# A change to a kernel

A Trainium2 kernel in raw Bass. Each change is traced through the code before it is run; then its result is given, and at the end why.

## The inputs

From the reference program:

~~~python
D_MODEL = 1024
BATCH = 1
SEQ = 256
DEPTH = 1
GRID_W = 64
CTX_LEN = 256
RET_HEADS = 4
RET_QK_DIM = 256
RET_V_DIM = 512
RET_QK_W = RET_HEADS * RET_QK_DIM
RET_V_W = RET_HEADS * RET_V_DIM
RET_CHUNK = 128
CONV_W = D_MODEL
CONV_K = 3
N_BRANCH = 2
N_GROUPS = 4
EXPERTS_PER_GROUP = 8
N_EXPERTS = N_GROUPS * EXPERTS_PER_GROUP
EXPERT_HIDDEN = 512
TOP_K_IN_GROUP = 2
ROPE_BASE = 10000.0
NORM_EPS = 1e-6
GN_EPS = 1e-5
OFF_Q = 0
OFF_K = OFF_Q + RET_QK_W
OFF_V = OFF_K + RET_QK_W
OFF_G = OFF_V + RET_V_W
OFF_CB = OFF_G + RET_V_W
OFF_CC = OFF_CB + CONV_W
OFF_CH = OFF_CC + CONV_W
OFF_GATE = OFF_CH + CONV_W
PROJ_W = OFF_GATE + N_BRANCH * D_MODEL
kernel_name = "hybrid_retention_shortconv_hmoe_dit"
_drawn_inputs = setup_inputs
def setup_inputs(seed: int = 0) -> dict:
    key = jax.random.key(seed)
    ks = jax.random.split(key, 24)
    nrm = jax.random.normal
    f32 = jnp.float32
    base_decay = -(5.0 + jnp.arange(RET_HEADS, dtype=f32)) * np.float32(np.log(2.0))
    return {
        'x': nrm(ks[0], (BATCH, SEQ, D_MODEL), f32),
        'c': nrm(ks[1], (BATCH, D_MODEL), f32),
        'ctx': nrm(ks[2], (BATCH, CTX_LEN, D_MODEL), f32),
        'c_ctx': nrm(ks[3], (D_MODEL,), f32),
        'w_mod': nrm(ks[4], (DEPTH, D_MODEL, 6 * D_MODEL), f32) * (0.5 * D_MODEL ** -0.5),
        'b_mod': nrm(ks[5], (DEPTH, 6 * D_MODEL), f32) * 0.02,
        'norm1_w': 1.0 + 0.02 * nrm(ks[6], (DEPTH, D_MODEL), f32),
        'norm2_w': 1.0 + 0.02 * nrm(ks[7], (DEPTH, D_MODEL), f32),
        'w_in': nrm(ks[8], (DEPTH, D_MODEL, PROJ_W), f32) * D_MODEL ** -0.5,
        'ret_log_decay': base_decay[None, None, :] + 0.1 * nrm(ks[9], (DEPTH, 2, RET_HEADS), f32),
        'ret_gn_w': 1.0 + 0.02 * nrm(ks[10], (DEPTH, RET_V_W), f32),
        'w_ret_o': nrm(ks[11], (DEPTH, RET_V_W, D_MODEL), f32) * RET_V_W ** -0.5,
        'conv_w': nrm(ks[12], (DEPTH, CONV_K, CONV_W), f32) * CONV_K ** -0.5,
        'w_conv_o': nrm(ks[13], (DEPTH, CONV_W, D_MODEL), f32) * CONV_W ** -0.5,
        'w_out': nrm(ks[14], (DEPTH, D_MODEL, D_MODEL), f32) * D_MODEL ** -0.5,
        'router_group_w': nrm(ks[15], (DEPTH, D_MODEL, N_GROUPS), f32) * D_MODEL ** -0.5,
        'router_group_b': 0.01 * nrm(ks[16], (DEPTH, N_GROUPS), f32),
        'router_expert_w': nrm(ks[17], (DEPTH, D_MODEL, N_EXPERTS), f32) * D_MODEL ** -0.5,
        'router_expert_b': 0.01 * nrm(ks[18], (DEPTH, N_EXPERTS), f32),
        'expert_w13': nrm(ks[19], (DEPTH, N_EXPERTS, D_MODEL, 2 * EXPERT_HIDDEN), f32) * D_MODEL ** -0.5,
        'expert_w2': nrm(ks[20], (DEPTH, N_EXPERTS, EXPERT_HIDDEN, D_MODEL), f32) * EXPERT_HIDDEN ** -0.5,
        'final_norm_w': 1.0 + 0.02 * nrm(ks[21], (D_MODEL,), f32),
    }
def setup_inputs(seed=0):
    import zlib
    import numpy as np
    out = dict(_drawn_inputs(seed))
    spreads = {}
    factors = {'norm1_w': 5.032,
     'norm2_w': 18.278,
     'ret_gn_w': 64.0,
     'router_group_b': 64.0,
     'router_expert_b': 64.0,
     'final_norm_w': 7.457}
    for name, (base, spread) in spreads.items():
        noise = np.random.default_rng([zlib.crc32(name.encode()), seed]).standard_normal(out[name].shape)
        drawn = base * np.exp(spread * noise) if base else spread * noise
        out[name] = jnp.asarray(drawn.astype(out[name].dtype))
    for name, factor in factors.items():
        out[name] = (out[name] * factor).astype(out[name].dtype)
    return out
~~~

## The kernel

This version passes the check below. Parts that the changes do not touch are left out, as marked.

~~~python
from contextlib import ExitStack
import numpy as np
import concourse.bass as bass
from concourse import mybir
F32 = mybir.dt.float32
F32R = mybir.dt.float32r
I32 = mybir.dt.int32
ACT = mybir.ActivationFunctionType
ALU = mybir.AluOpType
AX = mybir.AxisListType
P = 128
D = 1024
T = 256
# ... lines 14 to 17 left out
KT = D // P
NE = 32
NG = 4
# ... lines 21 to 24 left out
GN_EPS = 1e-5
BIG = 3.0e38
W_Q, W_K, W_V, W_G, W_CB, W_CC, W_CH, W_GATE = 0, 2, 4, 8, 12, 14, 16, 18
RAW = 3
HL = 2
# ... lines 30 to 50 stand in the diff
    return STEPS.index(step) + 1
def act_count(step):
    return sum(s[0] in ACT_KINDS for s in STEPS[:STEPS.index(step) + 1])
def dve_count(step):
    return sum(s[0] in DVE_KINDS for s in STEPS[:STEPS.index(step) + 1])
def block_kernel(nc, x, c, ctx_in, c_ctx, w_mod, b_mod, norm1_w, norm2_w, w_in, ret_log_decay, ret_gn_w,
                 w_ret_o, conv_w, w_conv_o, w_out, router_group_w, router_group_b, router_expert_w,
                 router_expert_b, expert_w13, expert_w2, final_norm_w, consts, out):
    stack = ExitStack()
    with stack:
        def sem(name):
            return stack.enter_context(nc.semaphore(name))
        BASE = -(-nc.sbuf_base // 64) * 64
        def at(name, kib, shape, dt=F32):
            return nc.alloc_sbuf_tensor_at(name, shape, dt, offset=BASE + int(kib * 1024))
# ... lines 66 to 72 left out
        xtok = at("xtok", 128, [P, 4, D])
# ... lines 74 to 82 left out
        att = at("att", 172, [P, 4, T])
        yn = at("yn", 172, [P, 2, DV])
        g_sb = at("g_sb", 176, [P, 4, T])
        yth = at("yth", 180, [P, 4, T], F32R)
        ytl = at("ytl", 184, [P, 4, T], F32R)
# ... lines 88 to 94 stand in the diff
        xres = at("xres", 120, [P, 2, D])
        hx2 = at("hx2", 120, [P, 2, D])
        hx2T = at("hx2T", 160, [P, KT, T])
        shift2 = at("shift2", 168, [P, D])
        scale2 = at("scale2", 176, [P, D])
        norm2 = at("norm2", 180, [P, D])
# ... lines 101 to 112 left out
        finw = at("finw", 194, [P, D])
        gate2 = at("gate2", 198, [P, D])
        small_at = [204.0]
        def small(name, shape, dt=F32):
            n = 1
            for s in shape[1:]:
                n *= s
            t = at(name, small_at[0], shape, dt)
            small_at[0] += -(-n * 4 // 32) * 32 / 1024
            return t
        ident = small("ident", [P, P])
        tri = at("tri", 193, [P, P])
        ones = at("ones", 193.5, [P, P])
        slot_no = small("slot_no", [P, P])
        vrow = at("vrow", 202, [64, P])
        cols = small("cols", [P, 64])
# ... lines 129 to 134 stand in the diff
        lgt = small("lgt", [P, 4, 8])
        stat = small("stat", [P, 4])
        gst = small("gst", [P, 2, 6])
        gmv = small("gmv", [P, 2, 2])
        grs = small("grs", [P, 2])
        cw = small("cw", [P, 2])
        ident2 = small("ident2", [P, CAP])
        desc = small("desc", [P, 8])
        eps = small("eps", [P, 2])
        rmax = small("rmax", [P, 2])
        rounds_i = small("rounds_i", [1, 1], I32)
        rw = at("rw", 172, [P, KT, NG + NE])
        rbias = at("rbias", 174, [P, NG + NE])
        lg = at("lg", 174.25, [P, 2, NG + NE])
        rt = at("rt", 174.75, [P, 2, 96])
        mask = at("mask", 175.5, [P, 2, NE])
        ps = stack.enter_context(nc.psum_tensor("ps", [P, 8, 512], F32))
        landed = [sem(f"landed{i}") for i in range(RAW)]
        hi_done, lo_done, chunk_done = sem("hi_done"), sem("lo_done"), sem("chunk_done")
        pe_step, act_step, dve_step = sem("pe_step"), sem("act_step"), sem("dve_step")
# ... lines 155 to 160 stand in the diff
        darg_ready, decay_ready = sem("darg_ready"), sem("decay_ready")
        gvar_ready, groot_ready = sem("gvar_ready"), sem("groot_ready")
        prod_ready, prod_hi = sem("prod_ready"), sem("prod_hi")
        gates_ready, hx2_ready, logit_ready, exp_ready = (
            sem(n) for n in ("gates_ready", "hx2_ready", "logit_ready", "exp_ready"))
        am_ready = sem("am_ready")
        routed, out_done = sem("routed"), sem("out_done")
        p_ready, pw_ready, g_full, x_hi, x_lo = (sem(n) for n in ("p_ready", "pw_ready", "g_full", "x_hi", "x_lo"))
        h_full, hs_ready, t_full, sa_ready, act_ready = (
            sem(n) for n in ("h_full", "hs_ready", "t_full", "sa_ready", "act_ready"))
        pt_full, sel_ready, cw_ready, y_full, y_hi, y_lo, s_done = (
            sem(n) for n in ("pt_full", "sel_ready", "cw_ready", "y_full", "y_hi", "y_lo", "s_done"))
        fin_ready = sem("fin_ready")
# ... lines 174 to 198 left out
        class Chain:
            def __init__(self, eng, s):
                self.eng, self.s, self.n = eng, s, 0
            def link(self, ins):
                self.n += 1
                ins.then_inc(self.s, 1)
                self.eng.wait_ge(self.s, self.n)
        def split_hi(eng, raw_slot, lands, part_slot):
            eng.wait_ge(landed[raw_slot], lands)
            for half in range(2):
                k = slice(4 * half, 4 * half + 4)
                eng.activation(hi[part_slot][:, k, :], raw[raw_slot][:, k, :], ACT.Copy).then_inc(hi_done, 1)
# ... lines 211 to 216 left out
        def mixer_slot_free(eng, j):
            if j >= HL:
                eng.wait_ge(pe_step, pe_count(CHUNKS[j - HL]))
# ... lines 220 to 233 left out
        def expert_slot_free(eng, r, place):
            m = number(r, place) - C0
            if isinstance(m, int) and m < HLB:
                eng.wait_ge(pe_step, pe_count(CHUNKS[C0 - 2 + min(m, 1)]))
# ... lines 238 to 249 left out
        def _(sp):
            sp.dma_start(vrow[0:8, :], c[0].rearrange("(k p) -> k p", p=P)).then_inc(in_landed["vecs"], 16)
            sp.dma_start(vrow[8:16, :], c_ctx.rearrange("(k p) -> k p", p=P)).then_inc(in_landed["vecs"], 16)
            sp.dma_start(vrow[16:24, :], norm1_w[0].rearrange("(k p) -> k p", p=P)).then_inc(in_landed["vecs"], 16)
            sp.dma_start(vrow[24:40, :], ret_gn_w[0].rearrange("(k p) -> k p", p=P)).then_inc(in_landed["vecs"], 16)
            sp.dma_start(vrow[40:64, :], conv_w[0].rearrange("t (k p) -> (t k) p", p=P)).then_inc(in_landed["vecs"], 16)
            sp.dma_start(xtok[:, 0:2, :], x[0].rearrange("(b p) n -> p b n", p=P)).then_inc(in_landed["x"], 16)
            sp.dma_start(xtok[:, 2:4, :], ctx_in[0].rearrange("(b p) n -> p b n", p=P)).then_inc(in_landed["ctx"], 16)
            for j, (kind, n) in enumerate(CHUNKS):
                if j >= RAW:
                    sp.wait_ge(lo_done, 2 * (j - RAW) + 2)
                wide_chunk, src = chunk_source(kind, n)
                dst = wide(raw[j % RAW]) if wide_chunk else raw[j % RAW][:, :, :]
                sp.dma_start(dst, src).then_inc(landed[j % RAW], 16)
            def load(r, place, src):
# ... lines 265 to 267 left out
                sp.dma_start(wide(raw[slot]) if wide_chunk else raw[slot][:, :, :], src).then_inc(landed[slot], 16)
# ... lines 269 to 293 left out
        def _(pool):
            for n, (tile, shape) in enumerate(CONSTS):
                dst = {"ident": ident, "rope": rope, "dist": dist, "slot_no": slot_no, "ident2": ident2, "desc": desc}.get(tile)
                if dst is None:
                    continue
                lo_col = CONST_AT[tile]
                src = consts[:, lo_col:lo_col + shape]
                flat = dst[:] if len(dst.shape) == 2 else dst[:].rearrange(
# ... lines 302 to 330 stand in the diff
            def after(act=None, dve=None):
                if act is not None:
                    pe.wait_ge(act_step, act_count(act))
                if dve is not None:
                    pe.wait_ge(dve_step, dve_count(dve))
# ... lines 336 to 341 left out
            def features_out(wh, wl, banks, operands, rows=8, tiles=4):
                for f in range(tiles):
                    col = slice(f * P, (f + 1) * P)
                    for o, (xh, xl, where) in enumerate(operands):
                        dst = banks(f, o)
                        for k in range(rows):
                            pe.matmul(dst, wh[:, k, col], xh[:, k, :], start=(k == 0), stop=False)
                            pe.matmul(dst, wh[:, k, col], xl[:, k, :], start=False, stop=False)
                            last = pe.matmul(dst, wl[:, k, col], xh[:, k, :], start=False, stop=(k == rows - 1))
                return last
            def tokens_out(dst, stat_h, stat_l, wh, wl):
                for k in range(8):
                    pe.matmul(dst, stat_h(k), wh[:, k, :], start=(k == 0), stop=False)
                    pe.matmul(dst, stat_l(k), wh[:, k, :], start=False, stop=False)
                    last = pe.matmul(dst, stat_h(k), wl[:, k, :], start=False, stop=(k == 7))
# ... lines 357 to 359 left out
            for step in STEPS:
                kind, j = step
                if kind == "TV":
                    pe.wait_ge(in_landed["consts"], 16 * 7)
                    pe.wait_ge(in_landed["vecs"], 16 * 5)
                    last = pe.transpose(ps[:, 5, 0:64], vrow[:, :], ident[0:64, 0:64])
                elif kind == "XT":
                    if j == 0:
                        pe.wait_ge(xn_ready, 4)
                    if j == 1:
                        after(dve=("TV", 0))
                    if j == 2:
                        after(act=("XT", 0), dve=("XT", 0))
                    for k in ((0, 1, 2, 3), (4, 5), (6, 7))[j]:
                        for t in range(4):
                            last = pe.transpose(ps[:, k % 6, t * P:(t + 1) * P], xtok[:, t, k * P:(k + 1) * P], ident[:, :])
                elif kind == "M":
# ... lines 377 to 388 stand in the diff
                elif kind == "MC":
                    after(act=("M", j))
                    if j >= 1:
                        after(dve=("MC", j - 1))
                    pe.wait_ge(brow_landed[j % 2], 16 * (j // 2 + 1))
# ... lines 394 to 413 stand in the diff
                    wh, wl = next_chunk()
                    if j == 1:
                        after(dve=("RO", 1))
                    last = features_out(wh, wl, half_banks(4), [(hxh, hxl, 0)])
# ... lines 418 to 424 stand in the diff
                        last = tokens_out(ps[:, t, :], lambda k: sh[:, k, b * P:(b + 1) * P],
                                          lambda k: sl[:, k, b * P:(b + 1) * P], wh, wl)
                elif kind == "S":
                    after(act=("K", j // 2), dve=("Q", j // 2))
                    if j >= 1:
                        after(dve=("RO", j - 1))
# ... lines 431 to 435 left out
                elif kind == "G":
                    wh, wl = next_chunk()
                    if j >= 1:
                        after(dve=("RO", j - 1))
                    last = features_out(wh, wl, half_banks(6), [(hxh, hxl, 0)])
                elif kind == "PV":
                    after(act=("V", j), dve=("S", j))
# ... lines 443 to 446 left out
                elif kind == "T":
                    after(act=("G", j), dve=("PV", j))
                    for e in range(4):
                        for b in range(2):
                            last = pe.transpose(ps[:, 6 + e // 2, T * (e % 2) + b * P:T * (e % 2) + (b + 1) * P],
                                                yn[:, b, e * P:(e + 1) * P], ident[:, :])
# ... lines 453 to 459 stand in the diff
                    last = features_out(wide(wh), wide(wl), half_banks(4), [(yth, ytl, 0)], rows=4, tiles=8)
                elif kind in ("CH", "CC", "CB", "GA", "GB"):
                    wh, wl = next_chunk()
                    first, prev_act, prev_dve = {
                        ("CH", 0): (0, ("K", 1), ("V", 3)), ("CC", 0): (2, ("V", 3), ("V", 3)),
                        ("CB", 0): (0, ("CH", 0), None), ("CH", 1): (0, None, ("CB", 0)),
                        ("CC", 1): (2, None, ("CC", 0)), ("CB", 1): (0, ("CH", 1), None),
                        ("GA", 0): (2, None, ("CC", 1)), ("GA", 1): (0, None, ("CB", 1)),
# ... lines 468 to 486 stand in the diff
                                                hx2[:, b, k * P:(k + 1) * P], ident[:, :])
                elif kind == "LG":
                    after(act=("HT", 0), dve=("HT", 0))
                    pe.wait_ge(in_landed["router"], 96)
                    for b in range(2):
                        for k in range(8):
                            last = pe.matmul(ps[:, 4, 64 * b:64 * b + NG + NE], hx2T[:, k, b * P:(b + 1) * P],
                                             rw[:, k, :], start=(k == 0), stop=(k == 7))
                elif kind == "PS":
                    after(dve=("LG", 0))
                    pe.matmul(ps[:, 5, 0:NE], tri[:, :], mask[:, 0, :], start=True, stop=True)
                    pe.matmul(ps[:, 5, NE:2 * NE], tri[:, :], mask[:, 1, :], start=True, stop=False)
                    pe.matmul(ps[:, 5, NE:2 * NE], ones[:, :], mask[:, 0, :], start=False, stop=True)
                    pe.matmul(ps[:, 5, 2 * NE:3 * NE], ones[:, :], mask[:, 0, :], start=True, stop=False)
# ... lines 501 to 507 stand in the diff
                n0, g0 = NE * r, (NE // 2) * r
                def gather(i):
                    pe.wait_ge(p_ready, g0 + i + 1)
                    for bank in range(2):
                        for k in range(4):
                            f = 4 * bank + k
                            for b in range(2):
                                last = pe.matmul(ps[:, 6 + bank, k * P:(k + 1) * P], hx2[:, b, f * P:(f + 1) * P],
# ... lines 516 to 558 left out
                def second_product(n, s, place, gathered):
# ... lines 560 to 568 left out
                    for half in range(2):
                        col = slice(half * 512, (half + 1) * 512)
# ... lines 571 to 608 left out
        def _(act):
            pe_at = lambda step: act.wait_ge(pe_step, pe_count(step))
            dve_at = lambda step: act.wait_ge(dve_step, dve_count(step))
            steps_done = [0]
            ch = Chain(act, act_chain)
            def done(ins):
                ins.then_inc(act_step, 1)
                steps_done[0] += 1
                act.wait_ge(act_step, steps_done[0])
            act.wait_ge(made, 1)
            for t in range(4):
                act.wait_ge(in_landed["x" if t < 2 else "ctx"], 16)
                ch.link(act.activation(xnT[:, 0:2, :], xtok[:, t, :].rearrange("p (a n) -> p a n", a=2), ACT.Square,
                                       accum_out=stat[:, t:t + 1]))
            act.activation(stat[:, :], stat[:, :], ACT.Sqrt, scale=1.0 / D, bias=eps[:, 0:1]).then_inc(roots, 1)
# ... lines 624 to 626 left out
            for step in STEPS:
# ... lines 628 to 633 left out
                if kind == "TV":
                    dve_at(("TV", 0))
                    ch.link(act.activation(csilu[:, :], cols[:, 0:16], ACT.Silu))
                    act.wait_ge(in_landed["decay"], 16)
                    ch.link(act.activation(lgt[:, 0, :], lgd[:, :], ACT.Exp))
                    ch.link(act.activation(lgt[:, 1, :], lgt[:, 0, :], ACT.Copy, scale=-1.0, bias=1.0))
                    done(act.activation(lgt[:, 2, :], lgt[:, 1, :], ACT.Ln))
                elif kind == "XT":
                    pe_at(step)
                    for n, k in enumerate(((0, 1), (4,), (6,))[j]):
# ... lines 644 to 658 stand in the diff
                        for k in range(KT):
                            last = act.activation(xnT[:, k, T:2 * T], xnT[:, k, T:2 * T], ACT.Identity,
                                                  scale=s1[:, k, 1:2], bias=modc[:, k, 1:2])
                        ch.link(last)
                        act.activation(hxh[:, :, :], xnT[:, :, 0:T], ACT.Copy).then_inc(hx_hi, 1)
                        act.activation(hch[:, :, :], xnT[:, :, T:2 * T], ACT.Copy).then_inc(hx_hi, 1)
                    pe_at(step)
                    done(act.activation(k_sb[:, :, T:2 * T], ps[:, 0:4, T:2 * T], ACT.Copy))
                elif kind == "V":
                    pe_at(step)
                    if j == 0:
                        dve_at(("Q", 0))
                    done(act.activation(v_sb[:, 0:2, :], ps[:, 0:2, :], ACT.Copy))
                elif kind == "S":
                    act.wait_ge(darg_ready, j + 1)
                    f, b = j, H + j
                    act.activation(att[:, 2:4, :], dist[:, :, :], ACT.Exp, scale=lgt[:, 0, f:f + 1], bias=lgt[:, 2, f:f + 1])
                    act.activation(g_sb[:, 0:2, :], dist[:, :, :], ACT.Exp, scale=lgt[:, 1, b:b + 1], bias=lgt[:, 2, b:b + 1])
                    done(act.activation(att[:, 0:2, :], darg[:, :, :], ACT.Exp))
                elif kind == "G":
                    pe_at(step)
                    dve_at(("S", j))
                    done(act.activation(g_sb[:, :, :], ps[:, 6:8, :].rearrange("p a (b t) -> p (a b) t", b=2), ACT.Silu))
                elif kind == "PV":
                    act.wait_ge(gvar_ready, j + 1)
                    done(act.activation(grs[:, :], gmv[:, :, 1], ACT.Sqrt, bias=eps[:, 1:2]))
                elif kind == "T":
                    act.wait_ge(prod_ready, j + 1)
                    done(act.activation(yth[:, :, :], g_sb[:, :, :], ACT.Copy))
                elif kind == "CH":
                    pe_at(step)
                    if j == 1:
                        dve_at(("CC", 0))
                    done(act.activation(ch_sb[:, :, :], ps[:, 0:2, :].rearrange("p a (b t) -> p (a b) t", b=2), ACT.Copy))
                elif kind == "CB":
                    act.wait_ge(prod_ready, H + j + 1)
                    done(act.activation(yth[:, :, :], conv_sb[:, :, :], ACT.Copy))
                elif kind in ("GA", "GB"):
                    pe_at(step)
                    dve_at({("GA", 0): ("CB", 1), ("GA", 1): ("GA", 0), ("GB", 0): ("GA", 1), ("GB", 1): ("GB", 0)}[step])
                    first = {("GA", 0): 2, ("GA", 1): 0, ("GB", 0): 2, ("GB", 1): 0}[step]
                    sig = act.activation(g_sb[:, :, :], ps[:, first:first + 2, :].rearrange("p a (b t) -> p (a b) t", b=2),
                                         ACT.Sigmoid)
                    if kind == "GA":
                        done(sig)
                    else:
                        sig.then_inc(gates_ready, 1)
# ... lines 706 to 711 stand in the diff
                    act.wait_ge(logit_ready, 1)
                    done(act.activation(rt[:, :, 80:85], rt[:, :, 72:77], ACT.Exp))
            def one_round(r):
                n0, g0 = NE * r, (NE // 2) * r
                def gathered_hi(i):
                    for bank in range(2):
                        act.wait_ge(g_full, 2 * (g0 + i) + bank + 1)
                        act.activation(xg[:, :, 4 * bank:4 * bank + 4, 0:CAP].rearrange("p s k c -> p k s c"),
                                       ps[:, 6 + bank, :].rearrange("p (k s c) -> p k s c", k=4, s=2),
                                       ACT.Copy).then_inc(x_hi, 1)
                def rows_hi(n, s, w2_place):
# ... lines 723 to 725 left out
                    for half in range(2):
# ... lines 727 to 730 left out
                        act.activation(yh[:, half, :], ps[:, 6 + half, :], ACT.Copy, scale=cw[:, s:s + 1])\
                           .then_inc(y_hi, 1)
                def expert(i, s, head=False, tail=False):
# ... lines 734 to 740 left out
                    for half in range(2):
# ... lines 742 to 745 left out
                        act.activation(hs[:, half, :], ps[:, 4 + half, :], ACT.Copy).then_inc(hs_ready, 1)
# ... lines 747 to 780 left out
            for b in range(2):
                act.wait_ge(squares, b + 1)
                act.activation(hs[:, :, :].rearrange("p a n -> p (a n)"), hx2[:, b, :], ACT.Square,
                               accum_out=stat[:, 2 + b:3 + b]).then_inc(act_chain, 1)
                ch.n += 1
                act.wait_ge(act_chain, ch.n)
                act.activation(stat[:, 2 + b:3 + b], stat[:, 2 + b:3 + b], ACT.Sqrt, scale=1.0 / D, bias=eps[:, 0:1])\
                   .then_inc(roots, 1)
        @block.vector
        def _(dve):
            pe_at = lambda step: dve.wait_ge(pe_step, pe_count(step))
            act_at = lambda step: dve.wait_ge(act_step, act_count(step))
            steps_done = [0]
            ch = Chain(dve, dve_chain)
            L = ch.link
            V = dve
            def done(ins):
                ins.then_inc(dve_step, 1)
                steps_done[0] += 1
                dve.wait_ge(dve_step, steps_done[0])
            def quad(first):
                return ps[:, first:first + 2, :].rearrange("p a (b t) -> p (a b) t", b=2)
            V.wait_ge(roots, 1)
            L(V.reciprocal(stat[:, :], stat[:, :]))
            for t in range(4):
                V.tensor_scalar(xtok[:, t, :], xtok[:, t, :], stat[:, t:t + 1], None, ALU.mult).then_inc(xn_ready, 1)
# ... lines 807 to 809 left out
            for step in STEPS:
# ... lines 811 to 814 left out
                if kind == "TV":
                    pe_at(step)
                    done(V.tensor_copy(cols[:, :], ps[:, 5, 0:64]))
                    act_at(("TV", 0))
# ... lines 819 to 830 left out
                if kind == "XT":
                    pe_at(step)
                    for k in ((2, 3), (5,), (7,))[j]:
                        last = V.tensor_copy(xnT[:, k, :], ps[:, k % 6, :])
                    done(last)
                elif kind == "MC":
                    pe_at(step)
# ... lines 838 to 850 stand in the diff
                            last = V.scalar_tensor_tensor(s1[:, :, v], modc[:, 8:16, v], 1.0, cols[:, 16:24], ALU.add, ALU.mult)
                        L(last)
                        act_at(("XT", 2))
                        for k in range(KT):
# ... lines 855 to 862 left out
                if kind in ("K", "Q"):
                    pe_at(step)
                    if kind == "K":
                        act_at(step)
                        src, dst, tmp = ps[:, 0:4, 0:T], k_sb[:, :, 0:T], q_sb
                        half = lambda lo_p, hi_p: ps[lo_p:hi_p, 0:4, 0:T]
                    else:
                        src, dst, tmp = quad(4), q_sb[:, :, :], att
# ... lines 871 to 942 left out
                elif kind == "CB":
# ... lines 944 to 947 left out
                    done(V.tensor_tensor(ytl[:, :, :], conv_sb[:, :, :], yth[:, :, :], ALU.subtract))
                elif kind == "GA":
                    act_at(step)
                    part = racc[:, 4 * j:4 * j + 4, :]
                    done(V.tensor_tensor(part, part, g_sb[:, :, :], ALU.mult))
                elif kind == "GB":
# ... lines 954 to 957 left out
                    act_at(step)
                    V.wait_ge(prod_ready, H + 2 + j + 1)
                    done(V.tensor_tensor(hcl[:, 4 * j:4 * j + 4, :], ra, hch[:, 4 * j:4 * j + 4, :], ALU.subtract))
                elif kind == "WO":
                    pe_at(step)
                    V.wait_ge(in_landed["xres"], 16)
                    col = slice(512 * j, 512 * j + 512)
                    for b in range(2):
                        last = V.tensor_tensor(x1[:, b, col], ps[:, 4 + 2 * j + b, :], gate1[:, col], ALU.mult)
                    L(last)
# ... lines 968 to 973 stand in the diff
                    L(last)
                    V.tensor_tensor(hx2[:, :, :], hx2[:, :, :], shift2[:, :].unsqueeze(1).to_broadcast([P, 2, D]),
                                    ALU.add).then_inc(hx2_ready, 1)
                    pe_at(step)
                    done(V.tensor_copy(hx2T[:, 4:8, :].rearrange("p (a b) t -> p a (b t)", b=2), ps[:, 2:4, :]))
                elif kind == "LG":
                    pe_at(step)
                    V.wait_ge(in_landed["router"], 96)
# ... lines 982 to 984 left out
                    L(V.tensor_tensor(lg[:, :, :], ps[:, 4, 0:128].rearrange("p (b n) -> p b n", b=2)[:, :, 0:NG + NE],
                                      rbias[:, :].unsqueeze(1).to_broadcast([P, 2, NG + NE]), ALU.add))
# ... lines 987 to 992 left out
                    Lg = lg[:, :, 0:NG]
                    Le = lg[:, :, NG:].rearrange("p b (g e) -> p b g e", g=NG)
# ... lines 995 to 1032 left out
            def one_round(r):
# ... lines 1034 to 1050 left out
                def gathered_lo(i):
                    for bank in range(2):
                        V.wait_ge(x_hi, 2 * (g0 + i) + bank + 1)
# ... lines 1054 to 1114 left out
            dve.wait_ge(in_landed["finw"], 16)
            for b in range(2):
                L(V.tensor_tensor(hx2[:, b, :], ps[:, 2 * b:2 * b + 2, :].rearrange("p a n -> p (a n)"), gate2[:, :], ALU.mult))
                V.tensor_tensor(hx2[:, b, :], hx2[:, b, :], x1[:, b, :], ALU.add).then_inc(squares, 1)
            for b in range(2):
                V.wait_ge(roots, 3 + b)
                L(V.reciprocal(stat[:, 2 + b:3 + b], stat[:, 2 + b:3 + b]))
# ... lines 1122 to 1128 stand in the diff
CONST_W = sum(n for _, n in CONSTS)
def constant_table():
    t = np.zeros((P, CONST_W), np.float32)
    def put(name, a):
        a = np.asarray(a, np.float32)
        a = a.reshape(a.shape[0], -1)
        t[:a.shape[0], CONST_AT[name]:CONST_AT[name] + a.shape[1]] = a
    p = np.arange(P)
    put("ident", np.eye(P))
    nf = QK // 4
    inv = np.float32(10000.0) ** (-np.arange(nf, dtype=np.float32) / np.float32(nf))
    tok = np.arange(T)
    ang = np.stack([(tok // GRID).astype(np.float32)[None, :] * inv[p % nf][:, None],
                    (tok % GRID).astype(np.float32)[None, :] * inv[p % nf][:, None]], 1).astype(np.float32)
    sign = np.where(p < nf, 1.0, -1.0)[:, None, None]
    put("rope", np.stack([np.cos(ang), np.sin(ang) * sign], 1))
    put("dist", tok[None, None, :] - (P * np.arange(2)[None, :, None] + p[:, None, None]))
    put("slot_no", np.broadcast_to(p[None, :] % CAP, (P, P)))
    put("ident2", np.concatenate([np.eye(CAP)] * 2))
    put("desc", np.broadcast_to(np.arange(8, 0, -1), (P, 8)))
# ... lines 1149 to 1154 stand in the diff
        "router_expert_b", "expert_w13", "expert_w2", "final_norm_w"]
def kernel(**inputs):
    import concourse.bacc as bacc
    from concourse.bass_utils import run_bass_kernel_spmd
    nc = bacc.Bacc("TRN2", target_bir_lowering=False, num_devices=1)
    arrays, args = {}, []
    for name in _INS + ["consts"]:
        a = constant_table() if name == "consts" else np.ascontiguousarray(inputs[name])
        arrays[f"in_{name}"] = a
        args.append(nc.dram_tensor(f"in_{name}", a.shape, mybir.dt.from_np(a.dtype), kind="ExternalInput").ap())
    out = nc.dram_tensor("out_0", (1, T, D), F32, kind="ExternalOutput").ap()
# ... lines 1166 to 1168 left out
~~~

## The check

Each version is built for the chip and then run in the instruction-level simulator with its race detector on. The run must end, and the outputs must be finite and agree with the reference within bounds. A version can fail by a data race, a semaphore race, a deadlock, NaN or inf, wrong values, a read of memory that it has not written, or a refusal by the build. The simulator fills memory that was never written with NaN and refuses most reads of bytes that still belong to an earlier tile. The race detector takes semaphore waits and drains, with what follows from them, as order. Queue order serves between TensorE's matmuls and transposes, except in the row-tile case below; on another engine it does not order a compute instruction's write after an earlier compute instruction's read, whatever the distance. It also counts as data races, when nothing orders them, two engines on one PSUM bank and 32-partition quadrant, reads included; two matmuls from different row tiles of one tiling mode into one bank and quadrant; and two Pool instructions in which different Q7 cores both read or both write the same 16 partitions, the cores being counted from each operand's start partition. A wait on an engine's compute instruction covers its earlier compute instructions. Most reads of SBUF or PSUM bytes last written under another tensor's name are refused, padding included.

## Change 1, to the kernel above

~~~diff
--- before.py
+++ after.py
@@ -30,21 +30,19 @@
 HLB = 3
 STEPS = ([("TV", 0), ("XT", 0), ("XT", 1), ("XT", 2)]
          + [(k, j) for j in range(4) for k in ("M", "MC")]
-         + [("K", 0), ("Q", 0), ("V", 0), ("S", 0), ("G", 0), ("PV", 0), ("V", 1), ("T", 0), ("RO", 0),
-            ("S", 1), ("G", 1), ("PV", 1), ("K", 1), ("T", 1), ("RO", 1),
-            ("Q", 1), ("V", 2), ("S", 2), ("G", 2), ("PV", 2), ("V", 3), ("T", 2), ("RO", 2),
-            ("S", 3), ("G", 3), ("PV", 3), ("CH", 0), ("T", 3), ("RO", 3),
+         + [("K", 0), ("Q", 0), ("V", 0), ("S", 0), ("G", 0), ("PV", 0), ("V", 1), ("M", 4), ("T", 0), ("RO", 0),
+            ("M", 5), ("S", 1), ("G", 1), ("PV", 1), ("K", 1), ("M", 6), ("T", 1), ("RO", 1),
+            ("M", 7), ("Q", 1), ("V", 2), ("S", 2), ("G", 2), ("PV", 2), ("V", 3), ("M", 8), ("T", 2), ("RO", 2),
+            ("M", 9), ("S", 3), ("G", 3), ("PV", 3), ("CH", 0), ("M", 10), ("T", 3), ("RO", 3),
             ("CC", 0), ("CB", 0), ("CH", 1), ("CC", 1), ("CO", 0), ("CB", 1), ("GA", 0), ("CO", 1),
-            ("GA", 1), ("GB", 0), ("GB", 1)]
-         + [(k, j) for j in (4, 5) for k in ("M", "MB")]
-         + [("WO", 0), ("WO", 1)]
-         + [(k, j) for j in range(6, 12) for k in ("M", "MB")]
-         + [("HT", 0), ("LG", 0), ("PS", 0)])
+            ("GA", 1), ("GB", 0), ("M", 11), ("GB", 1), ("MB", 4), ("MB", 5), ("WO", 0), ("WO", 1),
+            ("MA", 6), ("MA", 7), ("MB", 8), ("MB", 9), ("HT", 0), ("MA", 10), ("MA", 11), ("LG", 0), ("PS", 0)])
+M_BANK = {4: 4, 5: 0, 6: 4, 7: 0, 8: 4, 9: 0, 10: 4}
 CHUNKED = ("M", "K", "Q", "V", "G", "RO", "CH", "CC", "CB", "CO", "GA", "GB", "WO")
 CHUNKS = [s for s in STEPS if s[0] in CHUNKED]
 C0 = len(CHUNKS)
 assert C0 % RAW == 0
-ACT_KINDS = ("TV", "XT", "M", "K", "V", "S", "G", "PV", "T", "CH", "CB", "GA", "GB", "HT", "LG")
+ACT_KINDS = ("TV", "XT", "M", "K", "V", "S", "G", "PV", "T", "CH", "CB", "GA", "GB", "MA", "HT", "LG")
 DVE_KINDS = ("TV", "XT", "MC", "MB", "K", "Q", "V", "S", "PV", "T", "RO", "CC", "CB", "CO", "GA", "GB",
              "WO", "HT", "LG", "PS")
 def pe_count(step):
@@ -88,7 +86,8 @@
         rope = at("rope", 188, [P, 2, 2, T])
         dist = at("dist", 192, [P, 2, T])
         mrow = at("mrow", 194, [5, 2, 512])
-        gate1 = at("gate1", 198, [P, D])
+        mstack = at("mstack", 196, [40, 512])
+        gate1 = at("gate1", 188, [P, D])
         darg = at("darg", 202, [P, 2, T])
         zrow = at("zrow", 202, [1, 512])
         x1 = at("x1", 112, [P, 2, D])
@@ -129,6 +128,7 @@
         csilu = small("csilu", [P, 16])
         cs = small("cs", [P, 8, 4], F32R)
         selc = small("selc", [5, 2])
+        selm = small("selm", [40, 8])
         modc = small("modc", [P, 16, 2])
         s1 = small("s1", [P, 8, 2])
         lgd = small("lgd", [P, 8])
@@ -155,6 +155,7 @@
         act_chain, dve_chain = sem("act_chain"), sem("dve_chain")
         in_landed = {n: sem(f"in_{n}") for n in ("consts", "vecs", "x", "ctx", "decay", "xres", "norm2", "router", "finw")}
         brow_landed = [sem(f"brow{i}") for i in range(2)]
+        stacked, biases_landed = sem("stacked"), sem("biases_landed")
         made = sem("constants_made")
         xn_ready, hx_mod, hx_hi, hx_lo = sem("xn_ready"), sem("hx_mod"), sem("hx_hi"), sem("hx_lo")
         squares, roots = sem("squares"), sem("roots")
@@ -302,29 +303,33 @@
                     "p a t -> p (a t)" if len(dst.shape) == 3 else "p a b t -> p (a b t)")
                 pool.dma_start(flat, src).then_inc(in_landed["consts"], 16)
             pool.dma_start(selc[:, :], consts[0:5, CONST_AT["selc"]:CONST_AT["selc"] + 2]).then_inc(in_landed["consts"], 16)
+            pool.dma_start(selm[:, :], consts[0:40, CONST_AT["selm"]:CONST_AT["selm"] + 8]).then_inc(biases_landed, 16)
             pool.dma_start(lgd[:, :], ret_log_decay[0].rearrange("d h -> (d h)").partition_broadcast(P))\
                 .then_inc(in_landed["decay"], 16)
             pool.memset(eps[:, 0:1], NORM_EPS)
             pool.memset(eps[:, 1:2], GN_EPS).then_inc(made, 1)
-            mods = [s for s in STEPS if s[0] in ("MC", "MB")]
-            for j in range(12):
+            for j in range(4):
                 if j >= 2:
-                    pool.wait_ge(pe_step, pe_count(mods[j - 2]))
+                    pool.wait_ge(pe_step, pe_count(("MC", j - 2)))
                 pool.dma_start(mrow[4:5, j % 2, :], b_mod[0:1, 512 * j:512 * (j + 1)]).then_inc(brow_landed[j % 2], 16)
-                if j == 5:
-                    pool.wait_ge(pe_step, pe_count(("GB", 1)))
-                    pool.dma_start(xres[:, :, :], x[0].rearrange("(b p) n -> p b n", p=P)).then_inc(in_landed["xres"], 16)
-                    pool.wait_ge(dve_step, dve_count(("GB", 1)))
-                    pool.wait_ge(act_step, act_count(("GB", 1)))
-                    pool.dma_start(norm2[:, :], norm2_w[0].partition_broadcast(P)).then_inc(in_landed["norm2"], 16)
-                    pool.dma_start(rw[:, :, 0:NG], router_group_w[0].rearrange("(k p) n -> p k n", p=P)).then_inc(in_landed["router"], 16)
-                    pool.dma_start(rw[:, :, NG:], router_expert_w[0].rearrange("(k p) n -> p k n", p=P)).then_inc(in_landed["router"], 16)
-                    pool.dma_start(rbias[:, 0:NG], router_group_b[0].partition_broadcast(P)).then_inc(in_landed["router"], 16)
-                    pool.dma_start(rbias[:, NG:], router_expert_b[0].partition_broadcast(P)).then_inc(in_landed["router"], 16)
-                    pool.dma_start(tri[:, :], consts[:, CONST_AT["tri"]:CONST_AT["tri"] + P]).then_inc(in_landed["router"], 16)
-                    pool.dma_start(ones[:, :], consts[:, CONST_AT["ones"]:CONST_AT["ones"] + P]).then_inc(in_landed["router"], 16)
-                    pool.memset(zrow[:, :], 0.0).then_inc(made, 1)
-            pool.wait_ge(pe_step, pe_count(("MB", 11)))
+            pool.wait_ge(pe_step, pe_count(("MC", 3)))
+            pool.dma_start(mstack[32:40, :], b_mod[0, 2048:].rearrange("(r n) -> r n", n=512)).then_inc(biases_landed, 16)
+            for j in range(4, 12):
+                pool.wait_ge(act_step, act_count(("M", j)))
+                pool.dma_start(mstack[4 * (j - 4):4 * (j - 3), :], mrow[0:4, 0, :]).then_inc(stacked, 16)
+            pool.wait_ge(pe_step, pe_count(("GB", 1)))
+            pool.dma_start(xres[:, :, :], x[0].rearrange("(b p) n -> p b n", p=P)).then_inc(in_landed["xres"], 16)
+            pool.wait_ge(dve_step, dve_count(("GB", 1)))
+            pool.wait_ge(act_step, act_count(("GB", 1)))
+            pool.dma_start(norm2[:, :], norm2_w[0].partition_broadcast(P)).then_inc(in_landed["norm2"], 16)
+            pool.dma_start(rw[:, :, 0:NG], router_group_w[0].rearrange("(k p) n -> p k n", p=P)).then_inc(in_landed["router"], 16)
+            pool.dma_start(rw[:, :, NG:], router_expert_w[0].rearrange("(k p) n -> p k n", p=P)).then_inc(in_landed["router"], 16)
+            pool.dma_start(rbias[:, 0:NG], router_group_b[0].partition_broadcast(P)).then_inc(in_landed["router"], 16)
+            pool.dma_start(rbias[:, NG:], router_expert_b[0].partition_broadcast(P)).then_inc(in_landed["router"], 16)
+            pool.dma_start(tri[:, :], consts[:, CONST_AT["tri"]:CONST_AT["tri"] + P]).then_inc(in_landed["router"], 16)
+            pool.dma_start(ones[:, :], consts[:, CONST_AT["ones"]:CONST_AT["ones"] + P]).then_inc(in_landed["router"], 16)
+            pool.memset(zrow[:, :], 0.0).then_inc(made, 1)
+            pool.wait_ge(pe_step, pe_count(("MA", 11)))
             pool.dma_start(finw[:, :], final_norm_w.partition_broadcast(P)).then_inc(in_landed["finw"], 16)
         @block.tensor
         def _(pe):
@@ -377,12 +382,12 @@
                     wh, wl = next_chunk()
                     if j >= 2:
                         pe.wait_ge(act_step, act_count(("M", j - 1)))
-                    if j >= 6:
-                        after(dve=("WO", 1))
-                    if j == 4:
-                        after(act=("GB", 0), dve=("GB", 0))
-                    after(act=("TV", 0), dve=("TV", 0))
-                    bank = 6 if j < 4 or j >= 6 else 2
+                    bank = M_BANK.get(j, 6)
+                    act_reader, dve_reader = {
+                        4: (None, ("PV", 0)), 5: (("V", 1), None), 6: (None, ("PV", 1)),
+                        7: (("K", 1), ("K", 1)), 8: (None, ("PV", 2)), 9: (("V", 3), None),
+                        10: (None, ("PV", 3)), 11: (None, ("CO", 1))}.get(j, (("TV", 0), ("TV", 0)))
+                    after(act=act_reader, dve=dve_reader)
                     for k in range(8):
                         pe.matmul(ps[0:4, bank, :], cs[:, k, :], wh[:, k, :], start=(k == 0), stop=False)
                         last = pe.matmul(ps[0:4, bank, :], cs[:, k, :], wl[:, k, :], start=False, stop=(k == 7))
@@ -394,20 +399,22 @@
                     for f in range(4):
                         last = pe.matmul(ps[:, 7, 2 * f:2 * f + 2], mrow[0:5, j % 2, f * P:(f + 1) * P], selc[:, :],
                                          start=True, stop=True)
-                elif kind == "MB":
-                    after(act=("M", j))
-                    if j in (5, 7, 8, 9, 10, 11):
-                        after(dve=("MB", j - 1))
-                    pe.wait_ge(brow_landed[j % 2], 16 * (j // 2 + 1))
-                    bank = 7 if j >= 6 else 3
-                    last = pe.matmul(ps[:, bank, :], selc[:, 0:1].broadcast_to([5, P]), mrow[0:5, j % 2, :], start=True, stop=True)
+                elif kind in ("MB", "MA"):
+                    pe.wait_ge(stacked, 16 * 8)
+                    pe.wait_ge(biases_landed, 32)
+                    bank, act_reader, dve_reader = {
+                        4: (2, ("GB", 0), None), 5: (3, ("GB", 0), None), 6: (0, ("GB", 1), None),
+                        7: (1, ("GB", 1), None), 8: (2, None, ("MB", 4)), 9: (3, None, ("MB", 5)),
+                        10: (6, None, ("WO", 1)), 11: (7, None, ("WO", 1))}[j]
+                    after(act=act_reader, dve=dve_reader)
+                    last = pe.matmul(ps[:, bank, :], selm[:, j - 4:j - 3].broadcast_to([40, P]), mstack[:, :], start=True, stop=True)
                 elif kind == "K":
                     wh, wl = next_chunk()
                     if j == 0:
                         after(act=("XT", 2), dve=("MC", 3))
                         pe.wait_ge(hx_lo, 2)
                     else:
-                        after(act=("V", 1), dve=("V", 1))
+                        after(act=("M", 5), dve=("V", 1))
                     last = features_out(wh, wl, lambda f, o: ps[:, f, T * o:T * (o + 1)],
                                         [(hxh, hxl, 0), (hch, hcl, 1)])
                 elif kind == "Q":
@@ -418,7 +425,7 @@
                 elif kind == "V":
                     wh, wl = next_chunk()
                     prev = {0: ("K", 0), 1: ("V", 0), 2: ("K", 1), 3: ("V", 2)}[j]
-                    after(act=prev, dve=prev)
+                    after(act=("M", 7) if j == 2 else prev, dve=prev)
                     for t in range(4):
                         sh, sl = (hxh, hxl) if t < 2 else (hch, hcl)
                         b = t % 2
@@ -453,7 +460,7 @@
                 elif kind in ("RO", "CO"):
                     wh, wl = next_chunk()
                     if kind == "RO":
-                        after(dve=("T", j))
+                        after(act=("M", 4 + 2 * j), dve=("T", j))
                     else:
                         after(dve=("CB", j))
                         after(dve=("RO", 3) if j == 0 else ("CO", 0))
@@ -468,19 +475,18 @@
                         ("GB", 0): (2, ("GA", 0), None), ("GB", 1): (0, ("GA", 1), None)}[step]
                     after(act=prev_act, dve=prev_dve)
                     if step == ("CH", 0):
-                        after(act=("V", 3))
+                        after(act=("M", 9))
                     last = features_out(wh, wl, half_banks(first), [(hxh, hxl, 0)])
                 elif kind == "WO":
                     wh, wl = next_chunk()
                     after(dve=("GB", 1))
-                    if j == 0:
-                        after(dve=("CO", 1))
+                    after(act=("M", 11), dve=("CO", 1))
                     for b in range(2):
                         last = tokens_out(ps[:, 4 + 2 * j + b, :], lambda k: hch[:, k, b * P:(b + 1) * P],
                                           lambda k: hcl[:, k, b * P:(b + 1) * P], wh, wl)
                 elif kind == "HT":
                     pe.wait_ge(hx2_ready, 1)
-                    after(act=("GB", 1), dve=("MB", 5))
+                    after(act=("MA", 7), dve=("MB", 9))
                     for k in range(8):
                         for b in range(2):
                             last = pe.transpose(ps[:, k // 2, T * (k % 2) + b * P:T * (k % 2) + (b + 1) * P],
@@ -501,7 +507,7 @@
                     last = pe.matmul(ps[:, 5, 2 * NE:3 * NE], ones[:, :], mask[:, 1, :], start=False, stop=True)
                 last.then_inc(pe_step, 1)
             pe.wait_ge(made, 2)
-            after(dve=("PS", 0))
+            after(act=("MA", 11), dve=("PS", 0))
             for bank in range(4):
                 pe.matmul(ps[:, bank, :], zrow[0:1, 0:P], zrow[0:1, :], start=True, stop=False, skip_group_check=True)
             def one_round(r):
@@ -644,15 +650,15 @@
                         last = act.activation(xnT[:, k, :], ps[:, k % 6, :], ACT.Copy)
                     done(last)
                 elif kind == "M":
-                    if j == 6:
-                        dve_at(("WO", 1))
-                        for b in range(2):
-                            ch.link(act.activation(hx2T[:, 0:4, :].rearrange("p a n -> p (a n)"), x1[:, b, :], ACT.Square,
-                                                   accum_out=stat[:, b:b + 1]))
-                        act.activation(stat[:, 0:2], stat[:, 0:2], ACT.Sqrt, scale=1.0 / D, bias=eps[:, 0:1])\
-                           .then_inc(roots, 1)
-                    pe_at(step)
-                    done(act.activation(mrow[0:4, j % 2, :], ps[0:4, 6 if j < 4 or j >= 6 else 2, :], ACT.Copy))
+                    pe_at(step)
+                    if j > 4:
+                        act.wait_ge(stacked, 16 * (j - 4))
+                    done(act.activation(mrow[0:4, j % 2 if j < 4 else 0, :], ps[0:4, M_BANK.get(j, 6), :], ACT.Copy))
+                elif kind == "MA":
+                    pe_at(step)
+                    col = slice(512 * (j % 2), 512 * (j % 2) + 512)
+                    dst, bank = {6: (shift2, 0), 7: (shift2, 1), 10: (gate2, 6), 11: (gate2, 7)}[j]
+                    done(act.activation(dst[:, col], ps[:, bank, :], ACT.Copy))
                 elif kind == "K":
                     if j == 0:
                         act.wait_ge(hx_mod, 1)
@@ -706,6 +712,12 @@
                         act.wait_ge(prod_ready, H + 2 + j + 1)
                         done(act.activation(hch[:, 4 * j:4 * j + 4, :], racc[:, 4 * j:4 * j + 4, :], ACT.Copy))
                 elif kind == "HT":
+                    dve_at(("WO", 1))
+                    for b in range(2):
+                        ch.link(act.activation(hx2T[:, 0:4, :].rearrange("p a n -> p (a n)"), x1[:, b, :], ACT.Square,
+                                               accum_out=stat[:, b:b + 1]))
+                    act.activation(stat[:, 0:2], stat[:, 0:2], ACT.Sqrt, scale=1.0 / D, bias=eps[:, 0:1])\
+                       .then_inc(roots, 1)
                     pe_at(step)
                     done(act.activation(hx2T[:, 0:4, :].rearrange("p (a b) t -> p a (b t)", b=2), ps[:, 0:2, :], ACT.Copy))
                 elif kind == "LG":
@@ -838,13 +850,13 @@
                     done(V.tensor_copy(modc[:, 4 * j:4 * j + 4, :], ps[:, 7, 0:8].rearrange("p (f v) -> p f v", v=2)))
                 elif kind == "MB":
                     pe_at(step)
-                    src = ps[:, 7 if j >= 6 else 3, :]
+                    src = ps[:, 2 + j % 2, :]
                     col = slice(512 * (j % 2), 512 * (j % 2) + 512)
                     if j in (8, 9):
                         V.wait_ge(in_landed["norm2"], 16)
                         done(V.scalar_tensor_tensor(scale2[:, col], src, 1.0, norm2[:, col], ALU.add, ALU.mult))
                     else:
-                        done(V.tensor_copy({2: gate1, 3: shift2, 5: gate2}[j // 2][:, col], src))
+                        done(V.tensor_copy(gate1[:, col], src))
                 elif kind == "K":
                     if j == 0:
                         for v in range(2):
@@ -968,6 +980,7 @@
                     done(V.tensor_tensor(x1[:, :, col], x1[:, :, col], xres[:, :, col], ALU.add))
                 elif kind == "HT":
                     V.wait_ge(roots, 2)
+                    act_at(("MA", 7))
                     L(V.reciprocal(stat[:, 0:2], stat[:, 0:2]))
                     for b in range(2):
                         last = V.scalar_tensor_tensor(hx2[:, b, :], x1[:, b, :], stat[:, b:b + 1], scale2[:, :], ALU.mult, ALU.mult)
@@ -1122,7 +1135,7 @@
                 V.scalar_tensor_tensor(hx2[:, b, :], hx2[:, b, :], stat[:, 2 + b:3 + b], finw[:, :], ALU.mult,
                                        ALU.mult).then_inc(fin_ready, 1)
 CONSTS = [("ident", P), ("rope", 4 * T), ("dist", 2 * T), ("slot_no", P), ("ident2", CAP), ("desc", 8),
-          ("tri", P), ("ones", P), ("selc", 2)]
+          ("tri", P), ("ones", P), ("selc", 2), ("selm", 8)]
 CONST_AT = {}
 for _name, _n in CONSTS:
     CONST_AT[_name] = sum(n for m, n in CONSTS[:len(CONST_AT)])
@@ -1149,6 +1162,9 @@
     put("tri", p[:, None] < p[None, :])
     put("ones", np.ones((P, P)))
     put("selc", [[1, 0], [0, 1], [1, 0], [0, 1], [1, 1]])
+    row = np.arange(40)[:, None]
+    of = np.arange(8)[None, :]
+    put("selm", (row == 4 * of) | (row == 4 * of + 2) | (row == 32 + of))
     return t
 _INS = ["x", "c", "ctx", "c_ctx", "w_mod", "b_mod", "norm1_w", "norm2_w", "w_in", "ret_log_decay", "ret_gn_w",
         "w_ret_o", "conv_w", "w_conv_o", "w_out", "router_group_w", "router_group_b", "router_expert_w",
~~~

### Trace

1. Hunks in order.
- STEPS moves M 4 to 11 into the mixer and adds MA 6, 7, 10, 11. MB keeps 4, 5, 8, 9. M_BANK and ACT_KINDS change.
- mstack (196 KiB, [40,512]) is new, and gate1 moves from 198 to 188.
- Small selm and semaphores `stacked`, `biases_landed` are added.
- The Pool stream is rewritten: four bias rows, the bias block, eight stacking DMAs, then the old late loads.
- PE: waits of M, MB/MA, K, V, RO, CH, WO, HT and the zeroing matmuls.
- ACT: M, MA, and the squares moved to HT. DVE: MB, and a new wait in HT.
- CONSTS and table gain selm.

2. Which bytes do the new tensors share? mrow is 194 to 198: slot 0 at 194, slot 1 at 196. mstack covers slot 1. Slot 1 is last read by MC 3. Pool does `pool.wait_ge(pe_step, pe_count(("MC", 3)))` before any mstack write, and that covers ACT's M 3 write too, since MC 3 waited for it. gate1 at 188 to 192 covers rope, read by DVE in K and Q. MB 4 is a later DVE step, and every `done` waits on its own increment. Among the printed tensors no other lives there. Lines 74 to 82 and 101 to 112 are left out, so tenants of 188 to 202 there cannot be excluded.

3. Is there room for selm? The smalls from 204 KiB, in bytes: ident 512, slot_no 512, cols 256, csilu 64, cs 128, selc 32, selm 32, modc 128, s1 64, lgd 32, lgt 128, stat 32, gst 64, gmv 32, grs 32, cw 32, ident2 256 (CAP is 64, from k=4, s=2 filling 512), desc 32, eps 32, rmax 32, rounds_i 32. The sum is 2464, ending near 206.4 KiB plus BASE. The Trainium skill's SBUF page gives about 208 KiB usable; BASE is not shown, but 32 bytes of growth likely fits, since the old sum was only 32 less.

4. Stacking loop by hand. j=4: ACT writes mrow[0:4,0] after `pe_at(step)`; PE M 4 follows MC 2, slot 0's last reader. Pool waits for act M 4 and copies rows 0:4, stacked 16. j=5: ACT waits 16*(1) before overwriting slot 0. j=8: rows 16:20, ACT first waits 64. j=11: ACT waits 112, Pool copies rows 28:32, stacked 128. Only one copy is in flight at any time, so no wait is met by a mixture of increments. PE waits for the full 128. biases_landed gets 16 from selm and 16 from rows 32:40, and 32 needs both. All 40 rows are written under mstack's name. The source `b_mod[0, 2048:]` is 4096 = 8*512.

5. Are values right? selc column 0 picks rows 0, 2 and 4. selm column of picks 4*of, 4*of+2 and 32+of, which is the same sum for j = of+4. The table put uses 40 of 128 rows. Consts count: selm is not in the dict, so `continue` skips it and consts still gets 6+1 = 7 increments. Both operands are fp32 in SBUF from partition 0, output 512 columns in one bank.

6. Banks in the mixer. M 4 in bank 4: Q 0 is read before S 0, and M 4 waits for dve PV 0. PV cannot use banks 0 to 3, since V 1 waits only for V 0; its own lines are left out. RO 0 writes banks 4 to 7 and waits for act `4 + 2 * j` = M 4. M 5 in bank 0: ACT read banks 0:2 of V 1, waited. K 1 then waits for act M 5. M 6 waits PV 1, RO 1 waits M 6. M 7 waits both readers of K 1, V 2 waits act M 7 and dve K 1. M 8 and RO 2 repeat. M 9 waits act V 3; CH 0 waits act M 9. M 10 waits PV 3, RO 3 waits M 10. M 11 in bank 6 waits dve CO 1, and WO waits act M 11 and dve CO 1. Each hand-over has both ends.

7. Banks at the end. MB 4 and 5 take 2 and 3 after act GB 0, whose sigmoid read them. MA 6, 7 take 0 and 1 after act GB 1. MB 8, 9 wait for MB 4, 5. MA 10, 11 take 6, 7 after dve WO 1. HT writes 0 to 3 after act MA 7 and dve MB 9. Gathers into 6 and 7 come after `after(act=("MA", 11), dve=("PS", 0))`.

8. Are ACT's new SBUF writes ordered? shift2 at 168: ACT waits for PE MA 6, behind WO in the TensorE queue, and WO waited for dve GB 1; earlier mixer readers are covered. DVE HT adds `act_at(("MA", 7))` before reading it. gate2 is written after dve WO 1; its final DVE reads follow expert work behind PE's MA 11 wait. finw waits for PE MA 11, so mstack and, through stacked, mrow are finished.

9. Could the moved squares starve anything? ACT HT waits for dve WO 1, squares x1 into hx2T[:,0:4] with linked waits, then raises roots to 2. DVE HT waits for 2, raises hx2_ready, PE transposes, ACT copies. DVE reaches HT after MB 9, which needs norm2; Pool loads it after GB 1. No wait points to a later step.

10. Deadlock elsewhere? PE M 4 needs dve PV 0, which needs act PV 0, ahead of M 4 in ACT's order. PE MB 4 needs stacked 128, which needs act M 11, ahead of GB 1. Pool waits act M 11 before pe GB 1; neither needs Pool's later loads. M counts stay at twelve, so C0 is unchanged.

11. Expert slot reuse now keys on `CHUNKS[C0 - 2 + min(m, 1)]` = WO 0, WO 1 instead of M 10, M 11. Those are now the last users of the two mixer slots. The third slot's address is left out; WO 1 on PE is the last reader of hch and hcl.

12. Weighing: nothing found fails. The riskiest new access is ACT's overwrite of mrow slot 0 while a stacking DMA may read it, closed by `act.wait_ge(stacked, 16 * (j - 4))`. What remains is unseen tenants of 188 to 198 KiB during the mixer. The forecast is a pass.

Verdict before the run: it passes the check (chance of passing: 86 in 100).

### Result

The version passed the check.

## Why change 1 passed

A near version failed with a data race:

~~~text
RaceCondition: Single-core race (core 0)
READ(mstack_80) without proper synchronization with prior op WRITE(mstack_80) that updates stacked to 112, but this READ only waited on stacked >= 96. The prior op is SDMA packets on SWDGE queue 0 (qPoolDynamic) engines 0,1,2,3 (#20 on engine 0).
Prior Instruction I-521 :  PL DMACopy wait:S[act_step]>=37 out=[dt.float32@mstack_80_set+12288:[[512, 4], [1, 512]]] in=[dt.float32@mrow_79_set:[[1024, 4], [1, 512]]] queue=qPoolDynamic mode=Copy oob_is_err=True cce_op=AluOpType.bypass single_packet=False ant_dge_precooked=False  update:S[stacked]+=16
[cut]
~~~

From that version to this one:

~~~diff
--- before.py
+++ after.py
@@ -36,5 +36,5 @@
             ("M", 9), ("S", 3), ("G", 3), ("PV", 3), ("CH", 0), ("M", 10), ("T", 3), ("RO", 3),
             ("CC", 0), ("CB", 0), ("CH", 1), ("CC", 1), ("CO", 0), ("CB", 1), ("GA", 0), ("CO", 1),
-            ("GA", 1), ("GB", 0), ("GB", 1), ("M", 11), ("MB", 4), ("MB", 5), ("WO", 0), ("WO", 1),
+            ("GA", 1), ("GB", 0), ("M", 11), ("GB", 1), ("MB", 4), ("MB", 5), ("WO", 0), ("WO", 1),
             ("MA", 6), ("MA", 7), ("MB", 8), ("MB", 9), ("HT", 0), ("MA", 10), ("MA", 11), ("LG", 0), ("PS", 0)])
 M_BANK = {4: 4, 5: 0, 6: 4, 7: 0, 8: 4, 9: 0, 10: 4}
@@ -316,9 +316,8 @@
             pool.dma_start(mstack[32:40, :], b_mod[0, 2048:].rearrange("(r n) -> r n", n=512)).then_inc(biases_landed, 16)
             for j in range(4, 12):
-                if j == 11:
-                    pool.wait_ge(pe_step, pe_count(("GB", 1)))
-                    pool.dma_start(xres[:, :, :], x[0].rearrange("(b p) n -> p b n", p=P)).then_inc(in_landed["xres"], 16)
                 pool.wait_ge(act_step, act_count(("M", j)))
                 pool.dma_start(mstack[4 * (j - 4):4 * (j - 3), :], mrow[0:4, 0, :]).then_inc(stacked, 16)
+            pool.wait_ge(pe_step, pe_count(("GB", 1)))
+            pool.dma_start(xres[:, :, :], x[0].rearrange("(b p) n -> p b n", p=P)).then_inc(in_landed["xres"], 16)
             pool.wait_ge(dve_step, dve_count(("GB", 1)))
             pool.wait_ge(act_step, act_count(("GB", 1)))
@@ -402,5 +401,5 @@
                                          start=True, stop=True)
                 elif kind in ("MB", "MA"):
-                    pe.wait_ge(stacked, 16 * (j - 3))
+                    pe.wait_ge(stacked, 16 * 8)
                     pe.wait_ge(biases_landed, 32)
                     bank, act_reader, dve_reader = {
~~~

Every `MB` and `MA` matmul takes `mstack[:, :]`, all 40 rows, whichever `selm` column it uses; a zero weight does not stop a row being read. Each one therefore needs all eight stacking DMAs landed. `pe.wait_ge(stacked, 16 * 8)` waits for 128, and `pe.wait_ge(biases_landed, 32)` adds rows 32 to 39 and `selm`.

The near version waited for `16 * (j - 3)`, as if step j read only its own four rows. Its message names the copy with output offset 12288, which is 24 * 512: rows 24 to 27, j = 10, raising `stacked` to 112. Its `act_step>=37` equals the count for `("M", 10)`.

The message does not name the reader; it is likely `("MB", 4)`. That step itself waited for 16. Its wait on act `("GB", 0)` covers ACT's `("M", 10)`, which had waited for 16 * 6 = 96, the printed figure. Nothing ordered the read after the seventh copy, and the eighth was uncovered too.

The deciding rule comes from the code and the message: a read must be ordered after the completion of every DMA that wrote its bytes. The Trainium skill's DMA page says the same of the chip, where only the full increment means that the data has landed. A run of the near version on a chip: not run.

The trace in hindsight. The forecast was right. Step 4 decided it: it saw all 40 rows filled and "PE waits for the full 128", the very wait that the near version lacked. Step 12 ranked ACT's overwrite of `mrow` slot 0 as riskier; that access is closed too, but the near run broke on the matmul's read of `mstack`. Step 3's sum recounts to 2464 bytes. Step 2's doubt about unseen tenants of 188 to 202 KiB and step 3's doubt about BASE are settled by the pass, for the simulator. Step 6 rested on left-out lines for the PV banks, and step 11 for the third slot's address.

To carry over. When several DMAs fill rows of one buffer and a matmul contracts over all of them with a selector, check that its wait covers every row's DMA, zero-weighted rows included, and not only the rows that step selects.
